# A change to a kernel

A Trainium2 kernel in raw Bass. Each change is traced through the code before it is run; then its result is given, and at the end why.

## The inputs

From the reference program:

~~~python
D_MODEL = 1024
BATCH = 1
SEQ = 512
DEPTH = 2
HEAD_DIM = 64
MOBA_HEADS = 8
MOBA_BLOCK = 256
MOBA_TOPK = 3
MOBA_QCHUNK = 16
DIFF_HEADS = 4
DIFF_HEAD_DIM = 64
DIL_HEADS = 8
DIL_CONFIGS = ((128, 1), (512, 4), (2048, 16))
DIL_BLOCK = 128
MLA_HEADS = 4
MLA_Q_RANK = 256
MLA_KV_RANK = 128
MLA_NOPE_DIM = 128
MLA_ROPE_DIM = 64
MLA_V_DIM = 128
ROPE_THETA = 10000.0
Q_BLOCK = 128
REL_BUCKETS = 32
REL_MAX_DIST = 1024
N_BIAS_HEADS = MOBA_HEADS + DIFF_HEADS + DIL_HEADS
D_FF = 2816
CONV_WIDTH = 3
EPS = 1e-6
NEG = -1e30
N_EVEN = (DEPTH + 1) // 2
N_ODD = DEPTH // 2
MOBA_W = MOBA_HEADS * HEAD_DIM
DIFF_QK_W = DIFF_HEADS * 2 * DIFF_HEAD_DIM
DIFF_V_W = DIFF_HEADS * 2 * DIFF_HEAD_DIM
EVEN_IN_SPLIT = (MOBA_W, MOBA_W, MOBA_W, DIFF_QK_W, DIFF_QK_W, DIFF_V_W)
EVEN_IN = sum(EVEN_IN_SPLIT)
EVEN_MIX = MOBA_W + DIFF_V_W
DIL_W = DIL_HEADS * HEAD_DIM
ODD_IN_SPLIT = (DIL_W, DIL_W, DIL_W, MLA_Q_RANK, MLA_KV_RANK, MLA_ROPE_DIM)
ODD_IN = sum(ODD_IN_SPLIT)
def setup_inputs(seed=0):
    out = dict(first_inputs(seed))
    for name, value in second_inputs(seed + 1).items():
        if name != "x":
            out[name + "_2"] = value
    return out
def setup_inputs(seed=0):
    import zlib
    import numpy as np
    out = dict(_drawn_inputs(seed))
    spreads = {}
    factors = {'diff_lambda': 4.474,
     'diff_subln': 2.765,
     'odd_norm1': 7.144,
     'mla_q_norm': 8.0,
     'mla_kv_norm': 8.0,
     'ffn_conv_b': 3.023,
     'qk_norm_q_2': 7.352,
     'qk_norm_k_2': 6.979,
     'conv_b_2': 4.908}
    for name, (base, spread) in spreads.items():
        noise = np.random.default_rng([zlib.crc32(name.encode()), seed]).standard_normal(out[name].shape)
        drawn = base * np.exp(spread * noise) if base else spread * noise
        out[name] = __import__('jax').numpy.asarray(drawn.astype(out[name].dtype))
    for name, factor in factors.items():
        out[name] = (out[name] * factor).astype(out[name].dtype)
    return out
~~~

## The kernel

This version passes the check below. Parts that the changes do not touch are left out, as marked.

~~~python
from contextlib import ExitStack
import math
import numpy as np
import concourse.bass as bass
from concourse import mybir
F = mybir.dt.float32
FR = mybir.dt.float32r
ALU = mybir.AluOpType
ACT = mybir.ActivationFunctionType
S = 512
P = 128
DT = 8
# ... lines 13 to 16 left out
STRIP = 14 * 64
# ... lines 18 to 33 left out
    at, n = {}, 0
    for name, k in COLS1 + COLS2:
        at[name] = n
# ... lines 37 to 39 left out
CAT, CPER, NCOLS = column_starts()
STRIP_PARTS = {"causal": 4, "diff": 4, "na": 2}
def counts(kind, seg=None, fin=0, mix=0):
    c = dict(e=SEGMENTS[seg][0] if seg else 0, a=0, b=0, u=0, g=0, v=0, n=fin, s=0, h=0, x=0, z=0,
             m=0, d=fin, r=0, st=0, df=0, pl=0)
    if kind == "x_in":
        c.update(s=1 + DT, h=DT)
    elif kind == "v":
        c.update(v=1)
    elif kind == "q0":
        c.update(a=1, b=1)
    elif kind in ("causal", "na", "diff"):
        c.update(a=3, b=3, u=32, g=4, st=4 * STRIP_PARTS[kind], d=4 * UNIT_LINKS[kind], df=4 if kind == "diff" else 0)
    elif kind == "axial":
        c.update(a=3, b=8, u=32, g=4, d=4 * (UNIT_LINKS[kind] + TURN_LINKS), r=4)
    elif kind == "mla":
        c.update(a=8, b=8, u=16, g=4, d=4 * UNIT_LINKS[kind])
    elif kind == "mla_cq":
        c.update(a=1, b=1, d=fin)
    elif kind == "mla_kv":
        c.update(a=1, b=1, d=2)
    elif kind == "norm_small":
        c.update(d=1)
    elif kind == "norm_post":
        c.update(s=1 + DT, h=DT, x=DT, d=fin + DT)
    elif kind == "norm_final":
        c.update(s=1 + DT, h=DT, x=DT)
    elif kind == "out":
        c.update(a=4, b=4, s=1 + DT, h=0 if mix else DT)
    elif kind == "up1":
        c.update(a=FT, b=FT, z=FT, d=fin + FT * 2)
    elif kind == "up2":
        c.update(a=FT, b=FT, z=FT, d=fin + FT * 5)
    elif kind == "merge":
        c.update(a=24, b=24, m=8, d=4 * 2)
    elif kind == "axial_kv":
        c.update(b=3, v=1, d=fin + TURN_LINKS, r=1)
    elif kind == "pool":
        c.update(a=5, pl=4, d=(1 + 2 + 3 + 4) + 4 * 2)
# ... lines 79 to 81 left out
UNIT_LINKS = {"causal": 8, "na": 8 + 2, "diff": 8 + 4 + 1 + 3, "axial": 8, "mla": 4 + 1}
# ... lines 83 to 87 left out
Y_TURN = {"moba": (15, 23, 28, 36), "diff": (15, 23, 30, 38)}
Y_TURN["dil"] = Y_TURN["na"] = Y_TURN["moba"]
TURN = dict(scale=3, square=4, sum=5, root=5, cosine=6, rotate=7, turn=9)
PHASES1 = [
    ("x_in", counts("x_in")),
    ("moba_q0", counts("q0", "moba_q0")), ("moba_v", counts("v", "moba_v", fin=1)), ("moba", counts("causal", "moba_qk")),
    ("diff_q0", counts("q0", "diff_q0")), ("diff_v", counts("v", "diff_v")), ("diff", counts("diff", "diff_qk")),
# ... lines 95 to 104 left out
PHASES2 = [
    ("axial_kv", counts("axial_kv", "axial_kv", fin=1)), ("pool", counts("pool", "pool")),
    ("axial", counts("axial", "axial_q")),
    ("na_q0", counts("q0", "na_q0")), ("na_v", counts("v", "na_v")), ("na", counts("na", "na_qk")),
# ... lines 109 to 115 left out
    at, now = {}, {k: 0 for k in KEYS}
    for name, c in PHASES1 + PHASES2:
        at[name] = dict(now)
# ... lines 119 to 135 left out
def build(nc, x_in, weights, consts, cols_in, lam_in, rel_in, rpb_in, strips_rel, strips_na, out):
    with ExitStack() as ctx:
        def sb(name, shape, dt=F, stack=None):
            return (stack or ctx).enter_context(nc.sbuf_tensor(name, shape, dt))
        def sem(name):
            return ctx.enter_context(nc.semaphore(name))
# ... lines 142 to 166 left out
        probsT = [sb(f"probsT{i}", [P, S], F, inner) for i in range(2)]
        y_tok = [sb(f"y_tok{i}", [P, QT, P], F, inner) for i in range(2)]
        strip = [sb(f"strip{i}", [P, STRIP], F, inner) for i in range(2)]
        inner.close()
        region.close()
        region = ExitStack()
        squares = sb("squares", [P, DT, S], F, region)
        region.close()
        fence = sb("fence", [P, 2 * FT * S])
# ... lines 176 to 182 stand in the diff
        ident = sb("ident", [P, P])
        ones = sb("ones", [P, P])
        onesblk = sb("onesblk", [P, P])
        perm = [sb(f"perm{i}", [P, P]) for i in range(2)]
        rope = sb("rope", [P, 2, S])
        causal = sb("causal", [P, S])
        zero = sb("zero", [P, 1])
        namask = sb("namask", [P, 64])
        edge = sb("edge", [P, 4 * 16])
# ... lines 192 to 195 left out
        mn, den, rden, lrd, ss, rs4 = (stats[:, 8 * i:8 * i + 8] for i in range(6))
        held = stats[:, 58:59], stats[:, 59:60]
        rq_root = stats[:, 100:108]
        rq = stats[:, 108:116]
        rsT = stats[:, 96:100]
        neglam = stats[:, 48:49]
        lam2 = stats[:, 49:51]
        lame = stats[:, 51:53]
        rel_sb = y_tok[0][0:32, 0, 0:20]
# ... lines 205 to 210 stand in the diff
        key_rope = tmp[4]
        PA, PB, S0, S1, T0, T1, O0, O1 = (
            ctx.enter_context(nc.psum_tensor(n, [P, S], F))
            for n in ("PA", "PB", "S0", "S1", "T0", "T1", "O0", "O1"))
        SB, TB, OB = (S0, S1), (T0, T1), (O0, O1)
        GATE, VALUE, GELU, PROD = S0, S1, T0, T1
        const_in, table_in = sem("const_in"), sem("table_in")
        x_arrived = [sem(f"x_arrived{j}") for j in range(DT // 2)]
        skew_out = [sem(f"skew_out{i}") for i in range(3)]
        rope_in, rope_free = sem("rope_in"), sem("rope_free")
        raw_in = [sem("raw_in0"), sem("raw_in1")]
        w_head, w_split, entry_done = sem("w_head"), sem("w_split"), sem("entry_done")
        pa_taken, pb_taken = sem("pa_taken"), sem("pb_taken")
        s_ready, s_taken, p_ready = sem("s_ready"), sem("s_taken"), sem("p_ready")
        pt_ready, pt_copied = sem("pt_ready"), sem("pt_copied")
        o_ready, o_taken = sem("o_ready"), sem("o_taken")
        yt_ready, y_hi, y_split = sem("yt_ready"), sem("y_hi"), sem("y_split")
        strip_in = [sem("strip_in0"), sem("strip_in1")]
        v_ready, v_copied = sem("v_ready"), sem("v_copied")
        sq_ready, acc_done, st_ready = sem("sq_ready"), sem("acc_done"), sem("st_ready")
        std_ready, rs_ready = sem("std_ready"), sem("rs_ready")
        diag_ready, spread_ready = sem("diag_ready"), sem("spread_ready")
        sm_sq, sm_ss, sm_std, sm_f, sm_hi, sm_split = (
            sem(n) for n in ("sm_sq", "sm_ss", "sm_std", "sm_f", "sm_hi", "sm_split"))
        hh_ready, h_ready, x_post = sem("hh_ready"), sem("h_ready"), sem("x_post")
        gate_f = sem("gate_f")
        gelu_ready, act_f, act_hi, act_split = sem("gelu_ready"), sem("act_f"), sem("act_hi"), sem("act_split")
        m_f, m_hi, m_split, gate_ready, gate_done = sem("m_f"), sem("m_hi"), sem("m_split"), sem("gate_ready"), sem("gate_done")
        dvc = sem("dve_chain")
        yn_ss, yn_std, y_normed = sem("yn_ss"), sem("yn_std"), sem("y_normed")
        ax_sq, ax_ss, ax_n, ax_rot, ax_done = (sem(n) for n in ("ax_sq", "ax_ss", "ax_n", "ax_rot", "ax_done"))
        qn_ready, kn_ready, qr_ready, qr_raw, qr_rot, qr_done = (
            sem(n) for n in ("qn_ready", "kn_ready", "qr_ready", "qr_raw", "qr_rot", "qr_done"))
        kr_rot, kr_done = sem("kr_rot"), sem("kr_done")
        pool_f, pool_hi, pool_split, pool_out, pool_yhi = (
            sem(n) for n in ("pool_f", "pool_hi", "pool_split", "pool_out", "pool_yhi"))
        lam_dot, lam_exp, u_ready, u_done = sem("lam_dot"), sem("lam_exp"), sem("u_ready"), sem("u_done")
        stored = sem("stored")
# ... lines 249 to 253 left out
        def _(sp):
            def entry_pair(name, b, base, i):
                width = SEGMENTS[name][1]
                for s in range(2):
                    sp.wait_ge(w_split, b["e"] + 2 * i + s + 1)
                    sp.dma_start(raw[s][:, 0:width], flat(weights[name][bass.ds(base + 2 * i + s, 1)])
                                 ).then_inc(raw_in[s], 16)
            def entries(name, b, layer=None, first=0):
                count = SEGMENTS[name][0]
                base = 0 if layer is None else layer * count
                if first < count // 2:
                    with sp.Fori(first, count // 2) as i:
# ... lines 266 to 284 stand in the diff
                base = 0 if layer is None else layer * SEGMENTS[name][0]
                def group_strips(i):
                    for s in range(2):
                        strips(name, i, layer, s, b)
                if name == "moba_qk":
                    sp.wait_ge(skew_out[0], 16)
                if name == "diff_qk":
                    sp.wait_ge(skew_out[1], 16)
                group_strips(0)
                entry_pair(name, b, base, 0)
# ... lines 295 to 301 left out
            def skew(dst, src, semaphore):
                sp.dma_start(dst, src.rearrange("h (c n) -> h c n", c=1).to_broadcast(dst.shape)).then_inc(semaphore, 16)
# ... lines 304 to 306 left out
            sp.dma_start(rope[:, :, :], consts["rope_mla"]).then_inc(rope_in, 16)
            entries("diff_v", here("diff_v"))
            groups("diff_qk", here("diff"), "out0")
# ... lines 310 to 317 left out
            sp.wait_ge(rope_free, 1)
            sp.dma_start(rope[:, :, :], consts["rope_axial"]).then_inc(rope_in, 16)
            sp.wait_ge(skew_out[2], 16)
            with sp.Fori(0, LAYERS2) as layer:
# ... lines 322 to 326 left out
                groups("na_qk", here("na", layer), "merge", layer)
# ... lines 328 to 330 left out
            for j in range(DT):
                sp.wait_ge(x_post, START["norm_final"]["x"] + LAYERS2 * PER["x"] + j + 1)
                sp.dma_start(out[j * P:j * P + P, :], x[:, j, :]).then_inc(stored, 16)
            sp.wait_ge(stored, 16 * DT)
        @block.gpsimd
        def _(pool):
            nc.gpsimd.memset(zero[:, :], 0.0).then_inc(w_split, 1)
            nc.gpsimd.memset(one[:, :], 1.0).then_inc(w_split, 1)
            def split(name, b):
                count, width = SEGMENTS[name]
                with pool.Fori(0, count // 2) as i:
                    for s in range(2):
# ... lines 343 to 345 left out
                        nc.gpsimd.tensor_tensor(zero[:, :], zero[:, :], zero[:, :], ALU.add)
# ... lines 347 to 356 left out
        def _(pe):
            mm = nc.tensor.matmul
            def three(dst, wslices, rhs, first, last):
                h_, l_ = wslices
                rh, rl = rhs
                mm(dst, h_, rh, start=first, stop=False)
                mm(dst, h_, rl, start=False, stop=False)
                return mm(dst, l_, rh, start=False, stop=last)
# ... lines 365 to 381 left out
            def stat(b, spread_now=True):
                pe.wait_ge(acc_done, b["s"])
                pe.wait_ge(o_taken, b["u"] + 2)
                for t in range(QT):
                    last = mm(O1[:, 2 * t:2 * t + 2], acc[:, t * P:t * P + P], ones[:, 0:2], start=True, stop=True)
# ... lines 387 to 389 left out
            def spread(b):
                pe.wait_ge(diag_ready, b["n"] + 1)
                mm(O0[:, :], ones[:, :], acc[:, :], start=True, stop=True).then_inc(spread_ready, 1)
            def stat_small(at, srcs):
                for j in range(srcs):
                    pe.wait_ge(sm_sq, at + j + 1)
                    last = mm(O0[:, :], ones[:, :], tmp[j % 2][:, :], start=(j == 0), stop=(j == srcs - 1))
                last.then_inc(sm_ss, 1)
            def v_projection(b, y_in_banks=False, between=()):
                pe.wait_ge(s_taken, b["u"] + 2)
# ... lines 400 to 403 left out
                for e in range(4):
                    pe.wait_ge(w_split, b["e"] + e + 3)
                    s = e % 2
                    for kk in range(2):
                        k = 2 * e + kk
                        pe.wait_ge(h_ready, b["h"] - DT + k + 1)
                        for t in range(QT):
                            c = slice(t * P, t * P + P)
                            W = wh[s][:, kk * S:kk * S + S], wl[s][:, kk * S:kk * S + S]
                            mm(banks[t][:, :], hh[:, k, c], W[0], start=(k == 0), stop=False)
                            mm(banks[t][:, :], hh[:, k, c], W[1], start=False, stop=False)
                            last = mm(banks[t][:, :], hl[:, k, c], W[0], start=False, stop=(k == DT - 1))
# ... lines 416 to 420 left out
            def attend(b, n, kind, vcols, dv, wide_q=False, ahead=None, plan=None):
                u, g = b["u"], b["g"]
                for t in range(n + 3):
                    if t < n:
                        head, qt = t // 4, t % 4
                        L = S if kind == "axial" else (qt + 1) * P
                        pe.wait_ge(s_taken, u + t + 1)
                        if wide_q:
                            mm(SB[t % 2][:, 0:L], q_sb[:, qt * P:qt * P + P], k_sb[:, 0:L], start=True, stop=False)
                            mm(SB[t % 2][:, 0:L], qr_sb[:, qt * P:qt * P + P], key_rope[:, 0:L], start=False,
                               stop=True).then_inc(s_ready, 1)
                        else:
                            r = slice(64 * head, 64 * head + 64)
                            mm(SB[t % 2][:, 0:L], q_sb[r, qt * P:qt * P + P], k_sb[r, 0:L], start=True,
                               stop=True).then_inc(s_ready, 1)
# ... lines 436 to 439 left out
                    tt = t - 2
                    if 0 <= tt < n:
                        L = S if kind == "axial" else (tt % 4 + 1) * P
                        pe.wait_ge(p_ready, u + tt + 3)
                        pe.wait_ge(pt_copied, u + tt + 1)
                        if tt < 2:
                            pe.wait_ge(y_split, 2 * g + 1)
                        transposed(tt, L).then_inc(pt_ready, 1)
                    tv = t - 3
                    if 0 <= tv < n:
                        L = S if kind == "axial" else (tv % 4 + 1) * P
                        pe.wait_ge(pt_copied, u + tv + 3)
                        pe.wait_ge(o_taken, u + tv + 1)
                        weighted(tv, L, dv, lambda k: vcols(tv // 4, k)).then_inc(o_ready, 1)
# ... lines 454 to 456 left out
                for half in range(2):
                    for qt in (2 * half, 2 * half + 1):
                        last = nc.tensor.transpose(TB[half][:, qt % 2 * P:qt % 2 * P + P], y_tok[0][:, qt, :], ident[:, :])
                    last.then_inc(yt_ready, 1)
            def transposed(t, L):
                for k in range(L // P):
                    last = nc.tensor.transpose(TB[t % 2][:, k * P:k * P + P], probs[t % 2][:, k * P:k * P + P], ident[:, :])
                return last
            def weighted(t, L, dv, values):
                for k in range(L // P):
                    last = mm(OB[t % 2][:, 0:dv], probsT[t % 2][:, k * P:k * P + P], values(k), start=(k == 0),
                              stop=(k == L // P - 1))
                return last
            def qk_part(b, lo, hi, h_from=None):
                for j in range(lo, hi):
                    s, k = j // DT, j % DT
                    bank, taken, at = ((PA, pa_taken, b["a"]), (PB, pb_taken, b["b"]))[s]
# ... lines 474 to 487 left out
            def attention(b, b0, kind, last_parts=(), last_plan=()):
                u = b["u"]
                full = kind == "na"
                turns = Y_TURN[kind]
                end = turns[3]
                parts = sum((qk_parts({**b, **{n: b[n] + m * g for n, m in (("e", 2), ("a", 1), ("b", 1))}},
                                      2 * (b["g"] + max(g - 1, 0)) + 1)
                             for g in range(3)), []) + list(last_parts)
                slots = FILL * 3 + list(last_plan)
# ... lines 497 to 518 stand in the diff
                        part()
                    tt = t - 2
                    if 0 <= tt < 32:
                        if tt < 2:
                            pe.wait_ge(v_copied, 4 * b["v"] - 1 + tt)
                        pe.wait_ge(p_ready, u + tt + 3)
                        pe.wait_ge(pt_copied, u + tt + 1)
                        transposed(tt, span(tt)).then_inc(pt_ready, 1)
                    tv = t - 3
                    if 0 <= tv < 32:
                        if tv == 0:
# ... lines 530 to 536 stand in the diff
                            c = g * P + head * 64
                            weighted(tv, span(tv), 64, lambda k: V[:, k, c:c + 64]).then_inc(o_ready, 1)
            def y_turn(b, g, kind):
                if kind == "diff":
                    pe.wait_ge(y_normed, b["df"] + g + 1)
                else:
                    pe.wait_ge(o_taken, b["u"] + 8 * g + 8 + 2)
                if g < 3:
                    pe.wait_ge(pb_taken, b["b"] + min(g + 2, 3) + 1)
                for qt in range(QT):
                    last = nc.tensor.transpose((PB if g < 3 else O0)[:, qt * P:qt * P + P], y_tok[g % 2][:, qt, :],
                                               ident[:, :])
                last.then_inc(yt_ready, 2)
            def q_part(b, lo, hi):
                for k in range(lo, hi):
                    s = k // 4
                    if k == 0:
                        pe.wait_ge(pa_taken, b["a"] + 1)
# ... lines 555 to 559 left out
            def k_sum(bb, r_):
                pe.wait_ge(pb_taken, bb + 1)
                pe.wait_ge(ax_sq, r_ + 1)
                mm(PB[:, :], onesblk[:, :], tmp[3][:, :], start=True, stop=True).then_inc(ax_ss, 1)
            def q_sum(bb, r_):
                pe.wait_ge(pb_taken, bb + 1)
                pe.wait_ge(ax_sq, r_ + 1)
                for t in range(QT):
                    last = mm(PB[:, 2 * t:2 * t + 2], tmp[3][:, t * P:t * P + P],
                              onesblk[:, :].rearrange("p (h d) -> p h d", h=2)[:, :, 0], start=True, stop=True)
                last.then_inc(ax_ss, 1)
            def turn_rotate(bb, r_, src):
                pe.wait_ge(pb_taken, bb + 2)
                pe.wait_ge(ax_n, r_ + 1)
                mm(PB[:, :], perm[1][:, :], src[:, :], start=True, stop=True).then_inc(ax_rot, 1)
# ... lines 575 to 584 left out
            def mla(b):
                with pe.Fori(0, 2) as i:
                    for hd in range(2):
# ... lines 588 to 590 left out
                        pe.wait_ge(pa_taken, bi["a"] + 1)
# ... lines 592 to 595 left out
                        pe.wait_ge(pa_taken, bi["a"] + 2)
# ... lines 597 to 600 left out
                        mm(O0[:, :], perm[0][:, :], tmp[2][:, :], start=True, stop=True).then_inc(qr_rot, 1)
                        pe.wait_ge(pb_taken, bi["b"] + 2)
                        for t in range(QT):
                            c = slice(t * P, t * P + P)
                            W = wsl(hd, 0, P, 640)
                            mm(PB[:, c], yh[:, 10, c], W[0], start=True, stop=False)
                            mm(PB[:, c], yh[:, 10, c], W[1], start=False, stop=False)
                            last = mm(PB[:, c], yl[:, 10, c], W[0], start=False, stop=True)
                        last.then_inc(entry_done, 1)
                        pe.wait_ge(pa_taken, bi["a"] + 3)
# ... lines 611 to 613 left out
            def out_tiles(b, rhs, split_sem, split_at, per_tile, first=0):
                with pe.Fori(first, 4) as i:
                    pe.wait_ge(split_sem, split_at - per_tile)
                    pe.wait_ge(pa_taken, b["a"] + i + 1)
# ... lines 618 to 620 left out
            def out_part(b, s, k):
                bank, taken, at = ((PA, pa_taken, b["a"]), (PB, pb_taken, b["b"]))[s]
# ... lines 623 to 629 left out
            def up(b):
                def gate_and_value(i, h_from=None):
                    pe.wait_ge(pa_taken, b["a"] + i + 1)
# ... lines 633 to 639 left out
            def down(b):
                with pe.Fori(0, 4) as i:
                    for j, (bank, taken, key) in enumerate(((PA, pa_taken, "a"), (PB, pb_taken, "b"))):
# ... lines 643 to 651 left out
            def gate_part(b, k):
                if k == 0:
                    pe.wait_ge(pa_taken, b["a"] + 1)
# ... lines 655 to 665 left out
            def merge(b):
                def tiles(i, first):
                    for q in range(first, 6):
                        n = q % 3
                        pe.wait_ge(pa_taken, b["a"] + 6 * i + q + 1)
# ... lines 671 to 678 left out
            def axial_kv(b):
                pe.wait_ge(pb_taken, b["b"] + 1)
                pe.wait_ge(s_taken, b["u"] + 2)
                pe.wait_ge(pt_copied, b["u"] + 2)
                pe.wait_ge(y_split, 2 * b["g"] + 1)
                for k in range(DT):
# ... lines 685 to 688 left out
                    for t, bank in enumerate((S0, S1, T0, T1)):
                        c = slice(t * P, t * P + P)
                        mm(bank[:, 0:P], hh[:, k, c], W[0], start=(k == 0), stop=False)
                        mm(bank[:, 0:P], hh[:, k, c], W[1], start=False, stop=False)
                        mm(bank[:, 0:P], hl[:, k, c], W[0], start=False, stop=(k == DT - 1))
# ... lines 694 to 697 left out
            def pool_tiles(b, kv, ax):
                def pool_u(g):
                    pe.wait_ge(pa_taken, b["a"] + g + 1)
# ... lines 701 to 704 left out
                pe.wait_ge(pa_taken, b["a"] + 5)
# ... lines 706 to 712 left out
            def low_tiles(b, h_from=None):
                for s, (bank, taken, key) in enumerate(((PA, pa_taken, "a"), (PB, pb_taken, "b"))):
                    pe.wait_ge(taken, b[key] + 1)
                    project(bank[:, :], s, b["e"] + s, h_from=h_from if s == 0 else None).then_inc(entry_done, 1)
            def key_turn(b):
                pe.wait_ge(pb_taken, b["b"] + 2)
                pe.wait_ge(o_taken, b["u"] + 2)
                mm(O1[:, :], perm[0][:, :], c3[3][:, :], start=True, stop=True).then_inc(kr_rot, 1)
            pe.wait_ge(const_in, 16 * NFIRST)
            mm(S0[0:20, :], rel_sb, onehot[:, 0:S], start=True, stop=True).then_inc(u_ready, 1)
            mm(S1[0:20, 0:P], rel_sb, onehot[:, S:640], start=True, stop=True).then_inc(u_ready, 1)
# ... lines 724 to 737 left out
            attention(H("diff"), H("diff_q0"), "diff", first_out, [1, 1, 1, 1, 1, 1, 0, 0, 0, 2, 2, 1, 1, 1, 1])
# ... lines 739 to 757 left out
            with pe.Fori(0, LAYERS2) as l:
# ... lines 759 to 763 left out
                attention(H("na", l), H("na_q0", l), "na", first_gate, [1] * 12)
# ... lines 765 to 770 left out
        def _(act):
# ... lines 772 to 781 left out
            def renew_out(b, gain_at):
                with act.Fori(0, 4) as i:
                    for j, (taken, key) in enumerate(((pa_taken, "a"), (pb_taken, "b"))):
# ... lines 785 to 802 left out
            def soften(u, t, L):
                act.wait_ge(s_taken, u + t + 3)
                act.wait_ge(pt_ready, u + t + 1)
                A(probs[t % 2][:, 0:L], biased[t % 2][:, 0:L], ACT.Exp, scale=-1.0, bias=mn[:, t % 8:t % 8 + 1],
                  accum_out=den[:, t % 8:t % 8 + 1]).then_inc(p_ready, 1)
            def copy_turned(u, t, L):
                act.wait_ge(pt_ready, u + t + 3)
                act.wait_ge(o_ready, u + t + 1)
                A(probsT[t % 2][:, 0:L], TB[t % 2][:, 0:L], ACT.Copy).then_inc(pt_copied, 1)
# ... lines 812 to 815 left out
            def units(b, n, kind, ytile, ahead=None):
                u, g = b["u"], b["g"]
                act.wait_ge(o_taken, u + 2)
                for t in range(n + 2):
                    if t < n:
                        soften(u, t, S if kind == "axial" else (t % 4 + 1) * P)
                    tt = t - 2
                    if 0 <= tt < n:
                        copy_turned(u, tt, S if kind == "axial" else (tt % 4 + 1) * P)
                    if ahead is not None and t == TURN["square"]:
                        q_square(ahead["a"] + 2, b["gain"])
                    if ahead is not None and t == TURN["root"]:
                        q_root(ahead["r"])
                y_heads(g, tile(yh, ytile))
            def attention(b, kind, ytile):
                u, turns = b["u"], Y_TURN[kind]
                scale = SUBG if kind == "diff" else 1.0
# ... lines 833 to 842 stand in the diff
                        A(rs4[:, 4:8], ss[:, 0:4], ACT.Sqrt, scale=1.0 / P, bias=eps[:, 0:1]).then_inc(yn_std, 1)
                    if t - 1 in turns:
                        g = turns.index(t - 1)
                        act.wait_ge(yt_ready, 2 * (b["g"] + g) + 3)
                        A(tile(yh, ytile + g), (PB if g < 3 else O0)[:, :], ACT.Copy, scale=scale).then_inc(y_hi, 2)
            def turn_square(taken, at):
                act.wait_ge(taken, at)
                A(tmp[3][:, :], tmp[2][:, :], ACT.Square).then_inc(ax_sq, 1)
            def q_square(at, gain):
                turn_square(pa_taken, at)
# ... lines 853 to 864 left out
            def mla(b):
                with act.Fori(0, 2) as i:
                    for hd in range(2):
# ... lines 868 to 872 left out
                        act.wait_ge(s_ready, bi["u"] + 1)
                        A(q_sb[:, :], PA[:, :], ACT.Copy, scale=-MLA_SCALE).then_inc(pa_taken, 1)
# ... lines 875 to 881 left out
            def merge(b, l):
                with act.Fori(0, 4) as i:
                    for q in range(6):
                        n = q % 3
                        act.wait_ge(pa_taken, b["a"] + 6 * i + q + 2)
# ... lines 887 to 923 left out
            attention(H("diff"), "diff", 4)
# ... lines 925 to 930 left out
            act.wait_ge(pa_taken, H("mla_kv")["a"] + 2)
# ... lines 932 to 938 left out
            with act.Fori(0, LAYERS2) as l:
# ... lines 940 to 957 left out
                attention(H("na", l), "na", 8)
# ... lines 959 to 965 left out
        def _(dve):
# ... lines 967 to 990 left out
            def add_squares(b, j, buf):
                dve.wait_ge(sq_ready, b["q"] + j + 1)
                dve.wait_ge(acc_done, b["s"] + j + 1)
                TT(acc[:, :], acc[:, :], buf, ALU.add).then_inc(acc_done, 1)
# ... lines 995 to 1012 left out
            def norm_post(b, gcol, gain_at):
                factor(b); spread_factor(b)
                def renew(j):
# ... lines 1016 to 1019 left out
                    TT(x[:, j, :], x[:, j, :], tmp[3 + j % 2][:, :], ALU.add).then_inc(x_post, 1)
# ... lines 1021 to 1032 left out
            def v_copy(b):
                dve.wait_ge(o_ready, b["u"] + 2)
                for t in range(QT):
# ... lines 1036 to 1039 left out
                    TS(V[:, t, :], (S0, S1, T0, T1)[t][:, :], rsT[:, t:t + 1], None, ALU.mult).then_inc(v_copied, 1)
            def score(u, t, kind, L, bias):
                dve.wait_ge(s_ready, u + t + 2)
                dve.wait_ge(p_ready, u + t + 1)
                c = t % 8
                if kind == "axial":
                    at = 2 * (t % 4) + t // 4
                    TS(biased[t % 2][:, 0:L], SB[t % 2][:, 0:L], rq[:, at:at + 1], None, ALU.mult, ALU.min,
                       accum_out=mn[:, c:c + 1]).then_inc(s_taken, 1)
                else:
                    v.memset(held[t % 2], 0.0)
                    v.tensor_tensor_reduce(biased[t % 2][:, 0:L], SB[t % 2][:, 0:L], bias, 1.0, BIG * 4, ALU.add, ALU.min,
                                           mn[:, c:c + 1]).then_inc(s_taken, 1)
# ... lines 1053 to 1055 left out
            def y_low(g, ytile):
                for half in range(2):
                    dve.wait_ge(y_hi, 2 * g + half + 1)
                    c = slice(half * 256, half * 256 + 256)
                    TT(tile(yl, ytile)[:, c], TB[half][:, 0:256], tile(yh, ytile)[:, c].bitcast(F),
                       ALU.subtract).then_inc(y_split, 1)
            def units(b, n, kind, ytile, ahead=None):
                u, g = b["u"], b["g"]
                dv = P if kind == "mla" else 64
                for t in range(n + 4):
                    if t < n:
                        L = S if kind == "axial" else (t % 4 + 1) * P
                        score(u, t, kind, L, causal[:, (3 - t % 4) * P:S])
                    if 0 <= t - 2 < n:
                        invert(u, t - 2)
                    tv = t - 4
                    if 0 <= tv < n:
                        dve.wait_ge(o_ready, u + tv + 3)
                        if tv == 0:
                            dve.wait_ge(yt_ready, 2 * g + 1)
                        c = 0 if dv == P else 64 * (tv // 4)
                        TS(y_tok[0][:, tv % 4, c:c + dv], OB[tv % 2][:, 0:dv], rden[:, tv:tv + 1], None,
                           ALU.mult).then_inc(o_taken, 1)
                    if ahead is not None:
                        if t == TURN["scale"]:
                            scale_q(ahead)
                        elif t == TURN["cosine"]:
                            q_cosine(ahead["r"])
                        elif t == TURN["turn"]:
                            link(v.reciprocal(rq, rq_root))
# ... lines 1086 to 1100 stand in the diff
                        op1=ALU.add).then_inc(o_taken, 1)
            def y_squares(b, g):
# ... lines 1103 to 1109 stand in the diff
                link(v.reciprocal(rs4[:, 0:4], rs4[:, 4:8]))
                for qt in range(QT):
                    y = y_tok[g % 2][:, qt, :]
                    ins = TS(y, y, rs4[:, qt:qt + 1], None, ALU.mult)
                    if qt < 3:
# ... lines 1115 to 1123 stand in the diff
            def take_q(b, g):
                dve.wait_ge(entry_done, b["e"] + 3)
                STT(out=queries[g % 2][:, :], in0=PA[:, :], scalar=-0.125, in1=rs[:, :], op0=ALU.mult,
                    op1=ALU.mult).then_inc(pa_taken, 1)
            def take_k(b, g):
                dve.wait_ge(entry_done, b["e"] + 4)
                TT(keys[g % 2][:, :], PB[:, :], rs[:, :], ALU.mult).then_inc(pb_taken, 1)
            def attention(b, kind, ytile, after=None):
                u, turns = b["u"], Y_TURN[kind]
                full = kind == "na"
                per_group = 16 * STRIP_PARTS.get(kind, STRIP_PARTS["causal"])
                arrived = lambda g: 16 * b["st"] + per_group * (g + 1)
# ... lines 1136 to 1154 stand in the diff
                        y_scale(b, t - 4, kind)
                    if t < 24 and t % 8 == Q_AT:
                        take_q(ahead(g), g + 1)
                    if t < 24 and t % 8 == K_AT:
                        take_k(ahead(g), g + 1)
                    if after is not None and t == 29:
                        take_q(after, 0)
                    if after is not None and t == 36:
                        take_k(after, 0)
                    if kind == "diff" and t >= 12 and t % 8 == 4:
                        y_squares(b, t // 8 - 1)
                    if kind == "diff" and t >= 13 and t % 8 == 5:
                        y_norm(b, t // 8 - 1)
                    if t - 2 in turns:
                        g = turns.index(t - 2)
                        dve.wait_ge(y_hi, 2 * (b["g"] + g) + 2)
                        STT(out=yl[:, ytile + g, :], in0=(PB if g < 3 else O0)[:, :], scalar=SUBG if kind == "diff" else 1.0,
                            in1=yh[:, ytile + g, :].bitcast(F), op0=ALU.mult, op1=ALU.subtract).then_inc(y_split, 2)
                done(4 * UNIT_LINKS.get(kind, UNIT_LINKS["causal"]))
# ... lines 1174 to 1185 left out
            def turn(c, bb, r_, dst):
# ... lines 1187 to 1190 left out
                TT(dst, tmp[0][:, :], tmp[1][:, :], ALU.add).then_inc(ax_done, 1)
            def scale_q(b):
# ... lines 1193 to 1196 left out
                TT(tmp[2][:, :], PA[:, :], rs[:, :], ALU.mult).then_inc(pa_taken, 1)
            def axial_kv(b, l):
# ... lines 1199 to 1201 left out
                for t, bank in enumerate((S0, S1, T0, T1)):
                    TS(tmp[4][:, t * P:t * P + P], bank[:, 0:P], rsT[:, t:t + 1], None, ALU.mult).then_inc(v_copied, 1)
            def axial(b, l):
                b = after_first(b)
                with dve.Fori(0, 3) as i:
                    chain_at(b["d"] + TURN_LINKS + i * (UNIT_LINKS["axial"] + TURN_LINKS))
                    units(step(b, i, **STEP["axial"]), 8, "axial", i, ahead=step(b, i + 1, **STEP["axial"]))
                chain_at(b["d"] + TURN_LINKS + 3 * (UNIT_LINKS["axial"] + TURN_LINKS))
                units(step(b, 3, **STEP["axial"]), 8, "axial", 3)
            def mla(b):
                per = 4 + 1
                with dve.Fori(0, 2) as i:
                    for hd in range(2):
# ... lines 1215 to 1218 left out
                        STT(out=tmp[0][:, :], in0=tmp[2][:, :], scalar=-MLA_SCALE, in1=rope[:, 0, :], op0=ALU.mult,
                            op1=ALU.mult).then_inc(pa_taken, 1)
                        dve.wait_ge(kn_ready, bi["ml"] + 1)
                        dve.wait_ge(s_ready, bi["u"] + 1)
# ... lines 1223 to 1225 left out
                        dve.wait_ge(pa_taken, b["a"] + 4 * i + 2 * hd + 2)
                        TT(qr_sb[:, :], tmp[0][:, :], tmp[1][:, :], ALU.add).then_inc(qr_done, 1)
# ... lines 1228 to 1232 left out
            def x_add(b, e_per, gain_at):
                clear(b)
                with dve.Fori(0, 4) as i:
                    for j, (bank, taken) in enumerate(((PA, pa_taken), (PB, pb_taken))):
                        dve.wait_ge(entry_done, b["e"] + e_per * (2 * i + j + 1) + 2)
                        xt = tile(x, 2 * i + j)
                        TT(xt, xt, bank[:, :], ALU.add).then_inc(taken, 1)
                        remainder(b, 2 * i + j, gain_at)
                        add_squares(b, 2 * i + j, tmp[j][:, :])
            def mix_copy(b, e_per):
                clear(b)
                with dve.Fori(0, 4) as i:
                    for j, (bank, taken) in enumerate(((PA, pa_taken), (PB, pb_taken))):
# ... lines 1246 to 1248 left out
            def conv(dst, src, col, taps, last):
                w = lambda k: cols[:, bass.ds(col + k, 1)]
                link(TS(dst[:, :], src[:, :], w(taps[0][0]), w(3), ALU.mult, ALU.add))
                for n, (k, d) in enumerate(taps[1:]):
                    lo, hi = (d, S) if d > 0 else (0, S + d)
                    ins = STT(out=dst[:, lo:hi], in0=src[:, lo - d:hi - d], scalar=w(k), in1=dst[:, lo:hi], op0=ALU.mult,
                              op1=ALU.add)
# ... lines 1256 to 1259 left out
            def up(b, col, two):
# ... lines 1261 to 1263 left out
                with dve.Fori(0, FT) as i:
# ... lines 1265 to 1268 left out
                    TT(GATE[:, :], PA[:, :], rs[:, :], ALU.mult).then_inc(pa_taken, 1)
                    dve.wait_ge(pa_taken, b["a"] + i + 2)
# ... lines 1271 to 1283 left out
            def merge(b):
                with dve.Fori(0, 4) as i:
                    chain_at(b["d"] + i * 2)
                    for q in range(6):
# ... lines 1288 to 1290 left out
                        TT(tmp[3][:, :], PA[:, :], rs[:, :], ALU.mult).then_inc(pa_taken, 1)
# ... lines 1292 to 1295 left out
                        else:
                            TT(tmp[2][:, :], PB[:, :], tmp[0][:, :], ALU.mult).then_inc(pb_taken, 1)
                            dve.wait_ge(pb_taken, b["b"] + 6 * i + q + 2)
                            ins = TT(tmp[1][:, :], tmp[1][:, :], tmp[2][:, :], ALU.add)
# ... lines 1300 to 1308 left out
            def pooling(b, kv, ax, l):
                def front(g):
                    w = 2 << g
                    dve.wait_ge(entry_done, b["e"] + g + 3)
                    TT(wide[:, 16:16 + S], PA[:, :], rs[:, :], ALU.mult).then_inc(pa_taken, 1)
                    dve.wait_ge(pa_taken, b["a"] + g + 2)
                    src = wide
                    for k in range(g + 1):
                        dst = pooled[k % 2]
                        lo = (2 << k) - 1
                        link(TT(dst[:, lo:536], src[:, lo:536], src[:, lo - (1 << k):536 - (1 << k)], ALU.add))
# ... lines 1320 to 1332 left out
                dve.wait_ge(s_ready, kv["u"] + 1)
# ... lines 1334 to 1348 left out
            creds = ([entry_done] * 2 + [pa_taken, pb_taken, s_ready] + [s_taken] * 2 + [p_ready] * 2 + [pt_ready] * 2
# ... lines 1350 to 1357 left out
            link(STT(out=ubias[0:20, 0:S], in0=S0[0:20, :], scalar=-1.0, in1=negmask[:, 0:S], op0=ALU.mult, op1=ALU.add))
            STT(out=ubias[0:20, S:640], in0=S1[0:20, 0:P], scalar=-1.0, in1=negmask[:, S:640], op0=ALU.mult,
                op1=ALU.add).then_inc(u_done, 1)
            for k in range(2):
                v.tensor_tensor_reduce(tmp[1][:, 64 * k:64 * k + 64], lam[:, 128 * k:128 * k + 64], lam[:, 128 * k + 64:128 * k + 128],
                                       1.0, 0.0, ALU.mult, ALU.add, lam2[:, k:k + 1]).then_inc(lam_dot, 1)
# ... lines 1364 to 1367 left out
            link(TS(neglam, lame[:, 0:1], -LAM_INIT, None, ALU.add))
# ... lines 1369 to 1374 left out
            v_copy(H("diff_v")); attention(H("diff"), "diff", 4)
# ... lines 1376 to 1378 left out
            def take_low(b, j):
                dve.wait_ge(entry_done, b["e"] + j % 2 + 3)
                TT(c3[j][:, :], (PA, PB)[j % 2][:, :], rs[:, :], ALU.mult).then_inc((pa_taken, pb_taken)[j % 2], 1)
# ... lines 1382 to 1396 left out
            TT(key_rope[:, :], probsT[0][:, :], probsT[1][:, :], ALU.add).then_inc(kr_done, 1)
# ... lines 1398 to 1405 left out
            with dve.Fori(0, LAYERS2) as l:
# ... lines 1407 to 1410 left out
                dve.wait_ge(s_ready, q0["u"] + 1)
                take_q(q0, 0); take_k(q0, 0); v_copy(H("na_v", l))
                attention(H("na", l), "na", 8)
# ... lines 1414 to 1424 left out
PHASE_OF = {"moba_qk": "moba", "diff_qk": "diff", "dil_qk": "dil", "mla_head": "mla", "axial_q": "axial", "na_qk": "na"}
# ... lines 1426 to 1543 left out
def kernel(**inputs):
# ... lines 1545 to 1551 left out
    arrays.update({f"w_{k}": v for k, v in streams.items()})
    constants = shape_constants()
    arrays.update({f"c_{k}": v for k, v in constants.items()})
# ... lines 1555 to 1564 left out
~~~

## The check

Each version is built for the chip and then run in the instruction-level simulator with its race detector on. The run must end, and the outputs must be finite and agree with the reference within bounds. A version can fail by a data race, a semaphore race, a deadlock, NaN or inf, wrong values, a read of memory that it has not written, or a refusal by the build. The simulator fills memory that was never written with NaN and refuses most reads of bytes that still belong to an earlier tile.

## Change 1, to the kernel above

~~~diff
--- before.py
+++ after.py
@@ -176,7 +176,8 @@
         raw = [sb(f"raw{i}", [P, 1536]) for i in range(2)]
         wh = [sb(f"wh{i}", [P, 1536], FR) for i in range(2)]
         wl = [sb(f"wl{i}", [P, 1536], FR) for i in range(2)]
-        tmp = [sb(f"tmp{i}", [P, S]) for i in range(5)]
+        tmps = sb("tmps", [P, 5, S])
+        tmp = [tmps[:, i, :] for i in range(5)]
         rs = sb("rs", [P, S])
         acc = sb("acc", [P, S])
         cols = sb("cols", [P, NCOLS])
@@ -205,6 +206,7 @@
         onehot = strip[0][0:32, 0:640]
         negmask = strip[1][0:20, 0:640]
         ubias = wide = sb("wide", [P, 640])
+        strips_at = strip, [tmps[:, 2 * i:2 * i + 2, :].rearrange("p a n -> p (a n)") for i in range(2)]
         pooled = strip[0][:, 0:640], strip[1][:, 0:640]
         c3 = [biased[0], biased[1], probs[0], probs[1]]
         queries, keys = (q_sb, qr_sb), (k_sb, kr_sb)
@@ -266,19 +268,20 @@
                         entry_pair(name, b, base, i)
             quarter = [bass.AP(strips_rel.tensor, P - 1 - 32 * z, [[32 * 640, 20], [639, 32], [1, S]]) for z in range(4)]
             def strips(name, i, layer, s, b):
-                sp.wait_ge(s_taken, b["u"] + 2 if i == 0 else b["u"] + 8 * i + 4 * s - 2)
+                sp.wait_ge(s_taken, b["u"] + 2 + (0, 1, 8, 16)[i])
+                at = strips_at[i % 2][s]
                 if name == "na_qk":
                     head = layer * 8 + 2 * i + s
                     for rr in range(2):
                         src = bass.AP(strips_na.tensor, (1 - rr) * 127 + 63,
                                       [[64 * 1905, 16], [1904, 64], [127, 14], [1, 64]])
-                        sp.dma_start(strip[s][64 * rr:64 * rr + 64, :].rearrange("p (j k) -> p j k", j=14),
+                        sp.dma_start(at[64 * rr:64 * rr + 64, 0:STRIP].rearrange("p (j k) -> p j k", j=14),
                                      src[bass.ds(head, 1)].rearrange("a p j k -> (a p) j k")
                                      ).then_inc(strip_in[s], 16)
                 else:
                     head = {"moba_qk": 2 * i + s, "diff_qk": 8 + i, "dil_qk": 12 + 2 * i + s}[name]
                     for z in range(4):
-                        sp.dma_start(strip[s][32 * z:32 * z + 32, 0:S],
+                        sp.dma_start(at[32 * z:32 * z + 32, 0:S],
                                      quarter[z][bass.ds(head, 1)].rearrange("a p n -> (a p) n")
                                      ).then_inc(strip_in[s], 16)
             def groups(name, b, follow, layer=None):
@@ -497,22 +500,24 @@
                 slots += [0] * (end + 1 - len(slots))
                 assert sum(slots) == len(parts)
                 def span(t):
-                    return S if full else (t % 4 + 1) * P
+                    return S if full else (t // 2 % 4 + 1) * P
+                def score(t):
+                    g, head, qt = t // 8, t % 2, t // 2 % 4
+                    if t == 0:
+                        pe.wait_ge(pa_taken, b0["a"] + 2)
+                        pe.wait_ge(pb_taken, b0["b"] + 2)
+                    elif t % 8 == 0:
+                        pe.wait_ge(pa_taken, b["a"] + g + 1)
+                        pe.wait_ge(pb_taken, b["b"] + g + 1)
+                    if t < 2:
+                        pe.wait_ge(v_copied, 4 * b["v"] - 3 + t)
+                    pe.wait_ge(s_taken, u + t + 1)
+                    r = slice(64 * head, 64 * head + 64)
+                    mm(SB[head][:, 0:span(t)], queries[g % 2][r, qt * P:qt * P + P], keys[g % 2][r, 0:span(t)],
+                       start=True, stop=True).then_inc(s_ready, 1)
                 for t in range(end + 1):
-                    if t < 32:
-                        g, head, qt = t // 8, t // 4 % 2, t % 4
-                        if t == 0:
-                            pe.wait_ge(pa_taken, b0["a"] + 2)
-                            pe.wait_ge(pb_taken, b0["b"] + 2)
-                        elif t % 8 == 0:
-                            pe.wait_ge(pa_taken, b["a"] + g + 1)
-                            pe.wait_ge(pb_taken, b["b"] + g + 1)
-                        if t < 2:
-                            pe.wait_ge(v_copied, 4 * b["v"] - 3 + t)
-                        pe.wait_ge(s_taken, u + t + 1)
-                        r = slice(64 * head, 64 * head + 64)
-                        mm(SB[t % 2][:, 0:span(t)], queries[g % 2][r, qt * P:qt * P + P], keys[g % 2][r, 0:span(t)],
-                           start=True, stop=True).then_inc(s_ready, 1)
+                    if t < 32 and t % 2 == 0:
+                        score(t); score(t + 1)
                     if t in turns:
                         y_turn(b, turns.index(t), kind)
                     for part in parts[sum(slots[:t]):sum(slots[:t + 1])]:
@@ -530,7 +535,7 @@
                             pe.wait_ge(y_split, 2 * b["g"] + 1)
                         pe.wait_ge(pt_copied, u + tv + 3)
                         pe.wait_ge(o_taken, u + tv + 1)
-                        g, head = tv // 8, tv // 4 % 2
+                        g, head = tv // 8, tv % 2
                         if kind == "diff":
                             weighted(tv, span(tv), P, lambda k: V[:, k, g * P:g * P + P]).then_inc(o_ready, 1)
                         else:
@@ -833,10 +838,10 @@
                 act.wait_ge(o_taken, u + 2)
                 for t in range(turns[3] + 2):
                     if t < 32:
-                        soften(u, t, S if kind == "na" else (t % 4 + 1) * P)
+                        soften(u, t, S if kind == "na" else (t // 2 % 4 + 1) * P)
                     tt = t - 2
                     if 0 <= tt < 32:
-                        copy_turned(u, tt, S if kind == "na" else (tt % 4 + 1) * P)
+                        copy_turned(u, tt, S if kind == "na" else (tt // 2 % 4 + 1) * P)
                     if kind == "diff" and t >= 12 and t % 8 == 4:
                         g = (t - 12) // 8
                         act.wait_ge(yn_ss, 4 * b["df"] + 4 * g + 4)
@@ -1086,15 +1091,15 @@
                             turn(-0.125, ahead["b"], ahead["r"], q_sb[:, :])
                 y_low(g, ytile)
             def y_scale(b, t, kind):
-                u, g, qt, c = b["u"], t // 8, t % 4, t % 8
-                if kind == "diff" and c >= 4:
+                u, g, qt, c, head = b["u"], t // 8, t // 2 % 4, t % 8, t % 2
+                if kind == "diff" and head:
                     link(TT(lrd[:, c:c + 1], rden[:, c:c + 1], neglam, ALU.mult))
                 dve.wait_ge(o_ready, u + t + 3)
                 y = y_tok[g % 2][:, qt, :]
                 if kind != "diff":
-                    at = 64 * (c // 4)
+                    at = 64 * head
                     TS(y[:, at:at + 64], OB[t % 2][:, 0:64], rden[:, c:c + 1], None, ALU.mult).then_inc(o_taken, 1)
-                elif c < 4:
+                elif not head:
                     TS(y, OB[t % 2][:, 0:P], rden[:, c:c + 1], None, ALU.mult).then_inc(o_taken, 1)
                 else:
                     STT(out=y, in0=OB[t % 2][:, 0:P], scalar=lrd[:, c:c + 1], in1=y, op0=ALU.mult,
@@ -1103,7 +1108,7 @@
                 dve.wait_ge(o_taken, b["u"] + 8 * g + 8 + 2)
                 for qt in range(QT):
                     y = y_tok[g % 2][:, qt, :]
-                    v.tensor_tensor_reduce(tmp[0][:, qt * P:qt * P + P], y, y, 1.0, 0.0, ALU.mult, ALU.add,
+                    v.tensor_tensor_reduce(tmp[1][:, qt * P:qt * P + P], y, y, 1.0, 0.0, ALU.mult, ALU.add,
                                            ss[:, qt:qt + 1]).then_inc(yn_ss, 1)
             def y_norm(b, g):
                 dve.wait_ge(yn_std, b["df"] + g + 1)
@@ -1115,9 +1120,9 @@
                         link(ins)
                     else:
                         ins.then_inc(y_normed, 1)
-            def mask_strip(head, at):
+            def mask_strip(g, head, at):
                 dve.wait_ge(strip_in[head], at)
-                st = strip[head][:, :].rearrange("p (j k) -> p j k", j=14)
+                st = strips_at[g % 2][head][:, 0:STRIP].rearrange("p (j k) -> p j k", j=14)
                 link(STT(out=st, in0=st, scalar=-1.0,
                          in1=namask[:, :].rearrange("p (j k) -> p j k", j=1).to_broadcast([P, 14, 64]),
                          op0=ALU.mult, op1=ALU.add))
@@ -1136,19 +1141,17 @@
                 ahead = lambda g: {**b, "e": b["e"] + 2 * g}
                 chain_at(b["d"])
                 if full:
-                    mask_strip(0, arrived(0))
+                    mask_strip(0, 0, arrived(0)); mask_strip(0, 1, arrived(0))
                 for t in range(turns[3] + 3):
-                    g, head, qt = t // 8, t // 4 % 2, t % 4
-                    if full and t < 32 and t % 8 == 2:
-                        mask_strip(1, arrived(g))
-                    if full and t < 24 and t % 8 == 6:
-                        mask_strip(0, arrived(g + 1))
+                    g, head, qt = t // 8, t % 2, t // 2 % 4
+                    if full and t < 24 and t % 8 in (4, 5):
+                        mask_strip(g + 1, head, arrived(g + 1))
                     if t < 32:
                         if not full and qt == 0:
                             dve.wait_ge(strip_in[head], arrived(g))
                         L = S if full else (qt + 1) * P
                         at = (6 - 2 * qt) * 64 if full else (3 - qt) * P
-                        score(u, t, kind, L, strip[head][:, at:at + L])
+                        score(u, t, kind, L, strips_at[g % 2][head][:, at:at + L])
                     if 0 <= t - 2 < 32:
                         invert(u, t - 2)
                     if 0 <= t - 4 < 32:
~~~

### Trace

1. Hunks in order.
   - `tmp` becomes five slices of one tile `tmps` [P, 5, S], same bytes.
   - `strips_at` is added: set 0 is `strip`, set 1 is `tmps[:, 0:2]` and `tmps[:, 2:4]`, flattened to 1024 columns.
   - `strips` on the SP queue: wait becomes `s_taken >= u + 2 + (0, 1, 8, 16)[i]`, and the target is `strips_at[i % 2][s]`.
   - PE `attention`: unit order becomes head = t % 2, qt = t // 2 % 4; scores go out in pairs at even t.
   - PE weighted sums: head = tv % 2.
   - ScalarE `attention`: lengths follow the new order.
   - DVE `y_scale`: the same re-indexing.
   - `y_squares`: scratch moves from `tmp[0]` to `tmp[1]`.
   - `mask_strip` gains a group argument.
   - DVE `attention`: both masks before t = 0, later masks at t % 8 in (4, 5), strip chosen by group.

2. Unit order across engines. Units 0..7 are (head, qt) = (0,0),(1,0),(0,1),(1,1),...,(1,3). PE writes `SB[head]`, and head = t % 2, so DVE's `SB[t % 2]` is the same bank. Unit 5 has span (5 // 2 % 4 + 1) * 128 = 384 in PE, ScalarE and DVE (qt = 2). Unit 31 has qt 3, span 512, head 1 everywhere. `y_scale` for diff writes y at even t and combines at odd t, with `lrd` column c = t % 8 matching `rden`. The first write precedes the combine, since even t comes first. The indices agree.

3. Does issuing two scores at once lock PE? At t = 14, `score(15)` waits `s_taken >= u + 16`, which with two credits is scores 0..13. DVE reaches score 13 after `y_scale` of unit 8 at iteration 12. That needs `o_ready` for unit 8, which PE issued at t = 11. Score 13 also needs `p_ready >= u + 14`, softens 0..11. Soften 11 needs `pt_ready >= u + 12`, transposes 0..9, issued at PE t = 11. No cycle here. For DVE's `take_q` and `take_k`, the slot table `FILL` and `Q_AT`, `K_AT` are left out; nothing printed shows a cycle.

4. New bytes for set 1. In diff, moba and dil a strip is `at[..., 0:S]`, so only `tmp[0]` and `tmp[2]` are filled. Does `y_squares` overwrite a live strip? It now writes `tmp[1]`, columns 512..1023 of set 1 head 0, which diff never loads or reads. In na the strip is 896 wide and does reach `tmp[1]`, but `y_squares` is guarded by kind == "diff". `tmp[4]`, which is `key_rope`, lies outside both pairs. All four quarters z write 32 partitions each, so every byte read at 0:512 is written. Clear on data.

5. Do strip loads overwrite strips still read? Set 0 is reused at i = 2 after `s_taken >= u + 10`, all eight group 0 scores. Set 1 is reused at i = 3 after `u + 18`, all group 1 scores. At i = 1 the wait is `u + 3`, the first score of the phase; earlier DVE work on `tmp` precedes that score in the queue. At i = 0, set 0 was last read by group 2 of an earlier phase. The buffers are protected against overwriting.

6. Arrivals are the remaining half. Both sets increment the same `strip_in[s]`, four DMAs of 16 per group and head. DVE waits `strip_in[head] >= arrived(g)`, with arrived(0) = base + 64 and arrived(1) = base + 128. Can a later group's DMA be in flight while an earlier group's wait is open? In the old code i = 1, s = 0 waited `u + 6`, four scores, and s = 1 waited `u + 10`, eight scores. Each came after a score that had passed the earlier arrival wait for that head, so a count could only come from one group.

7. New code, group 1, s = 1. SP waits `s_taken >= u + 3`, which proves unit 0 only. Unit 0 is head 0, so DVE has passed `strip_in[0] >= base + 64`. The wait on `strip_in[1] >= base + 64` belongs to unit 1 (t = 1, head 1, qt 0) and is still to come. By the `s_taken` wait alone, SP could therefore issue four group 1 DMAs on `strip_in[1]` with group 0's own four outstanding. If that happened, increments from group 1 could help make up the 64, and score 1 would then read an unfinished quarter of `strip[1]`.

8. Does queue order save that? The Trainium skill's DMA page says completion is not FIFO per issuing engine, and that two in-flight DMAs sharing one semaphore let a wait pass before the first has fully landed; it asks for one semaphore per in-flight slot. Both groups are issued from SP, and sharing the queue does not by itself order their completions.

9. Group 2 repeats it. i = 2 waits `u + 10`, scores 0..7. The wait for arrived(1) = base + 128 is at t = 8 and t = 9, after score 7, so group 2 increments can count towards it. i = 3 at `u + 18` has the same relation to arrived(2) at t = 16. In steady state the lookahead is exactly one group ahead of a wait not yet passed.

10. Does na suffer as well? There both arrived(0) waits stand before t = 0, so `u + 3` covers them. Masks for group 1 wait at t = 4 and 5, before score 7, so `u + 10` covers arrived(1). na closes; moba, diff and dil, with their wait at qt == 0, do not.

11. Could entry pairs interposed on SP order it? `entry_pair` waits on `w_split`, which the printed code never ties to `strip_in`. The rest of `groups`, at lines 295 to 301, is left out; a chain through split and PE slots might delay group 1, though no printed line makes it wait for score 1.

12. Weighing: addressing, spans and overwriting hold. The exposed point is the shared `strip_in[s]` with two groups outstanding, first met in the moba phase at unit 1's wait, and repeated for each later group. The forecast is a report that a wait can be met by different increments.

Verdict before the run: it fails with a semaphore race (chance of passing: 22 in 100).

### Result

The version failed with a semaphore race.

~~~text
SemaphoreRace: DVE (I-10362) waits for semaphore $128 strip_in0 >= 128, which can be met by SP (I-110) (incremented it to 80), SP (I-111) (incremented it to 96), SP (I-112) (incremented it to 112), SP (I-113) (incremented it to 128) and also by SP (I-113) (incremented it to 128), SP (I-124) (incremented it to 144), SP (I-125) (incremented it to 160), SP (I-126) (incremented it to 176): on hardware the wait may pass after either.
~~~

## Trying a fix

Step 9, with step 7 as its group 1 form: at `strip_in0 >= 128`, I-110 to I-113 are group 1's loads and I-124 to I-126 group 2's. Each reload must follow the score whose arrival wait precedes it: 0/1, 8/9 or 16/17.

~~~diff
--- before.py
+++ after.py
@@ -269,5 +269,5 @@
             quarter = [bass.AP(strips_rel.tensor, P - 1 - 32 * z, [[32 * 640, 20], [639, 32], [1, S]]) for z in range(4)]
             def strips(name, i, layer, s, b):
-                sp.wait_ge(s_taken, b["u"] + 2 + (0, 1, 8, 16)[i])
+                sp.wait_ge(s_taken, b["u"] + 2 + (8 * i - 7 + s if i else 0))
                 at = strips_at[i % 2][s]
                 if name == "na_qk":
~~~

The thresholds become u + 3/4, u + 11/12 and u + 19/20 for heads 0/1, so every new increment follows the previous arrival wait on its semaphore. They stay below the original u + 6/10, 14/18 and 22/26, which argues against a new SP deadlock. Both sets remain, loaded ahead of units 8, 16 and 24. The main risk is a hidden conflict on `tmps` in left-out code at a phase boundary. Chance of passing: 82 in 100.

The patched version passed the check.

The run confirms that the report is gone; the patched version was not run on a chip. The patch cures the fault and keeps both strip sets, giving up only part of the lookahead: later thresholds for head 1 in group 1 and for both heads in groups 2 and 3. "Each reload must follow" is too wide: in `na`, the `mask_strip` waits before t = 0 and at `t % 8 in (4, 5)` already closed the order. The calls of `strips` for groups 1 to 3 stand in the left-out part of `groups`, so where SP reaches them is not shown.

## Why change 1 failed

For a `>=` wait, an increment that the wait does not count is safe when it is ordered after the wait or after the increments counted; queue order alone supplies neither. The message says that the wait may pass after either set of increments, and the Trainium skill's DMA page says that completion is not FIFO per issuing engine. Before the change, `u + 8 * i + 4 * s - 2` put each reload past a score behind that head's wait. A score on a chip could therefore read a strip quarter that has not landed; the change was not run there.

The trace in hindsight. The forecast was right, and step 9 decided it. Steps 6 and 8 supply the old protection and the rule, though step 6's "four DMAs of 16 per group and head" does not fit `na`, where `STRIP_PARTS` gives two.

Step 12 is not borne out in "first met in the moba phase at unit 1's wait": the report is for unit 8's wait. Step 7's pair on `strip_in[1]` is not reported; whether it could arise rests on the left-out part of `groups` that step 11 admits. The patched version orders that load after unit 1 in any case.

Step 5 is false in "At i = 0, set 0 was last read by group 2 of an earlier phase": `onehot` and `negmask` use `strip` before moba, and `pooled` does before na. Its ordering for `tmp` covers DVE only; the patched version, whose thresholds are no earlier than the change's, passed.

To carry over. When a change issues DMA loads earlier on a semaphore that earlier loads also increment, check that the new increments are ordered after the consumer's wait on the earlier loads or after the increments which that wait counts, not merely that the target buffer is free.
